# A change to a kernel

A Trainium2 kernel in raw Bass. Each change is traced through the code before it is run; then its result is given, and at the end why.

## The inputs

From the reference program:

~~~python
D_MODEL = 1024
BATCH = 1
SEQ = 1024
DEPTH = 1
HEAD_DIM = 64
SB_HEADS = 8
SB_WIDTH = SB_HEADS * HEAD_DIM
CONV_GROUPS = 4
CONV_WIDTH_CH = CONV_GROUPS * HEAD_DIM
MEM_HEADS = 4
MEM_WIDTH = MEM_HEADS * HEAD_DIM
MIX_WIDTH = SB_WIDTH + CONV_WIDTH_CH + MEM_WIDTH
N_MEM = 256
CONV_K = 3
SB_BLOCK = 128
EPS = 1e-6
SPLIT_POINTS = [
    SB_WIDTH,
    2 * SB_WIDTH,
    3 * SB_WIDTH,
    3 * SB_WIDTH + CONV_WIDTH_CH,
    3 * SB_WIDTH + 2 * CONV_WIDTH_CH,
    3 * SB_WIDTH + 3 * CONV_WIDTH_CH,
    3 * SB_WIDTH + 3 * CONV_WIDTH_CH + MEM_WIDTH,
]
PROJ_WIDTH = 3 * SB_WIDTH + 3 * CONV_WIDTH_CH + MEM_WIDTH + MIX_WIDTH
_first_inputs = first_inputs
_narrow_inputs = first_inputs
GRID_W = 64
CTX_LEN = 256
N_Q_HEADS = 8
N_KV_HEADS = 2
Q_GROUP = N_Q_HEADS // N_KV_HEADS
ATT_Q_W = N_Q_HEADS * HEAD_DIM
ATT_KV_W = N_KV_HEADS * HEAD_DIM
Q_BLOCK = 128
ROPE_THETA = 10000.0
ROPE_AXIS_DIM = HEAD_DIM // 2
HY_W = D_MODEL // 4
HY_ORDER = 2
HY_SHORT = 3
def setup_inputs(seed=0):
    out = dict(first_inputs(seed))
    for name, value in second_inputs(seed + 1).items():
        if name != "x":
            out[name + "_2"] = value
    for name, value in third_inputs(seed + 2).items():
        if name != "x":
            out[name + "_3"] = value
    return out
def setup_inputs(seed=0):
    import zlib
    import numpy as np
    out = dict(_drawn_inputs(seed))
    spreads = {}
    factors = {'ctx_2': 8.0,
     'c_ctx_2': 4.371,
     'norm1_g_2': 7.047,
     'norm2_g_2': 7.163,
     'q_gain_2': 8.0,
     'k_gain_2': 8.0,
     'hy_short_b_2': 8.0,
     'hy_f_b1_2': 7.163,
     'hy_f_b2_2': 6.294,
     'hy_f_freq_2': 8.0}
    for name, (base, spread) in spreads.items():
        noise = np.random.default_rng([zlib.crc32(name.encode()), seed]).standard_normal(out[name].shape)
        drawn = base * np.exp(spread * noise) if base else spread * noise
        out[name] = jnp.asarray(drawn.astype(out[name].dtype))
    for name, factor in factors.items():
        out[name] = (out[name] * factor).astype(out[name].dtype)
    return out
~~~

## The kernel

This version passes the check below. Parts that the changes do not touch are left out, as marked.

~~~python
from contextlib import ExitStack
import numpy as np
import concourse.bass as bass
from concourse import mybir
from concourse.bass import ds
F32 = mybir.dt.float32
I32 = mybir.dt.int32
U32 = mybir.dt.uint32
ALU = mybir.AluOpType
ACT = mybir.ActivationFunctionType
AX = mybir.AxisListType
P = 128
T = 1024
# ... lines 14 to 32 left out
    def sb(self, name, shape, dt=F32):
        return self.ctx.enter_context(self.nc.sbuf_tensor(f"{self.name}_{name}", shape, dt))
    def ps(self, name, shape):
        return self.ctx.enter_context(self.nc.psum_tensor(f"{self.name}_{name}", shape, F32))
    def sem(self, name):
        self.sems.append(self.nc.alloc_semaphore(f"{self.name}_{name}"))
        return self.sems[-1]
# ... lines 40 to 67 left out
        out_sb = [ph.sb(f"out{s}", [P, tokens]) for s in range(2)]
# ... lines 69 to 77 left out
        block = ph.block()
        @block.sync
        def _(sp):
            def load(i, s, m=P):
                sp.dma_start(w_sb[s][:, :, 0:m], w_view[:, :, ds((i * 2 + s) * P + w_col0, m)]).then_inc(w_loaded[s], 16)
# ... lines 83 to 97 left out
            def split(i, s, m=P, loop=False):
                dve.wait_ge(w_loaded[s], i * 16 + 16)
                if loop:
                    dve.wait_ge(acc_ready[s], i * NH)
                split_hi(nc, w_hi[s][:, :, 0:m], w_sb[s][:, :, 0:m]).then_inc(w_hi_ready[s], 1)
                dve.wait_ge(w_hi_ready[s], i + 1)
                nc.vector.tensor_tensor(w_lo[s][:, :, 0:m], w_sb[s][:, :, 0:m], w_hi[s][:, :, 0:m].bitcast(F32),
                                        ALU.subtract).then_inc(w_split[s], 1)
# ... lines 106 to 199 left out
        turned = [[ph.ps(f"turned{s}{b}", [P, 4, P]) for b in range(NB)] for s in range(2)]
# ... lines 201 to 203 left out
        block = ph.block()
        @block.sync
        def _(sp):
            def load(i, s):
                sp.dma_start(rows[s][:, :], src_dram[ds((i * 2 + s) * P, P), :]).then_inc(rows_loaded[s], 16)
# ... lines 209 to 227 left out
        def _(dve):
            for s in range(2):
                dve.sem_inc(copied[s], NB)
            with dve.Fori(0, pairs) as i:
                for s in range(2):
                    for b in range(NB):
                        dve.wait_ge(turned_ready[s], i * NB + (b + 1))
                        nc.vector.tensor_copy(dst[:, 4 * b:4 * b + 4, ds((i * 2 + s) * P, P)],
                                              turned[s][b][:, :, :]).then_inc(copied[s], 1)
# ... lines 237 to 240 left out
        turned = [[ph.ps(f"turned{s}{b}", [P, 4, P]) for b in range(NB)] for s in range(4)]
        rows_loaded, turned_ready = [ph.sem(f"rows_loaded{s}") for s in range(ROWS)], [ph.sem(f"turned_ready{b}") for b in range(NB)]
        copied = [ph.sem(f"copied{b}") for b in range(NB)]
        block = ph.block()
        @block.sync
        def _(sp):
            for s in range(ROWS):
                sp.dma_start(rows[s][:, :], src_dram[s * P:(s + 1) * P, :]).then_inc(rows_loaded[s], 16)
# ... lines 249 to 259 left out
        def _(dve):
            for s in range(NT):
                dve.wait_ge(turned_ready[0], s + 1)
                nc.vector.tensor_copy(dst[:, 0:4, s * P:(s + 1) * P], turned[s % 4][0][:, :, :]).then_inc(copied[0], 1)
            dve.wait_ge(copied[0], NT)
        @block.scalar
        def _(act):
            for s in range(NT):
                act.wait_ge(turned_ready[1], s + 1)
                nc.scalar.activation(dst[:, 4:8, s * P:(s + 1) * P], turned[s % 4][1][:, :, :], ACT.Copy).then_inc(copied[1], 1)
            act.wait_ge(copied[1], NT)
# ... lines 271 to 286 left out
        stored = ph.sem("stored")
        block = ph.block()
# ... lines 289 to 396 left out
def context_phase(nc, name, ident, ones, block_ones, rows_dram, g_norm, scale_cols, shift_cols, w_k, w_v, k_gain, k_out, v_out,
                  src, src_scale, final_g, gain, last_gain, inv, first_inv):
    NC, KC, NH = N_CTX, KD, T // HALF
# ... lines 400 to 409 left out
        ctx_log, ctx_inv, k_sq, k_log, k_inv, k_sb, v_sb = (ph.sb(n, [P, NC]) for n in ("ctx_log", "ctx_inv", "k_sq", "k_log", "k_inv", "k", "v"))
# ... lines 411 to 413 left out
        turned = [ph.ps(f"turned{b}", [P, 4, P]) for b in range(2)]
# ... lines 415 to 421 left out
        ctx_scaled, hi_ready, lo_ready = ph.sem("ctx_scaled"), ph.sem("hi_ready"), ph.sem("lo_ready")
# ... lines 423 to 428 left out
        stored = ph.sem("stored")
        block = ph.block()
# ... lines 431 to 606 left out
        out_sb = [ph.sb(f"out{s}", [P, T]) for s in range(2)]
# ... lines 608 to 615 left out
        block = ph.block()
# ... lines 617 to 622 left out
            def load(i, s, m=P):
                sp.dma_start(w_sb[s][:, :, 0:m], w_view[:, :, ds(col0(i, s, m), m)]).then_inc(w_loaded[s], 16)
# ... lines 625 to 639 left out
            def copy_out(i, s, m=P):
                act.wait_ge(out_free[s], i * 16 + 16)
                for h in range(NH):
                    act.wait_ge(acc_ready[s], i * NH + (h + 1))
                    nc.scalar.activation(out_sb[s][0:m, at(h)], acc[s][h][0:m, :], ACT.Copy).then_inc(copied[s], 1)
                act.wait_ge(copied[s], i * NH + 2 * NH)
                act.dma_start(out_dram[ds(col0(i, s, m), m), :], out_sb[s][0:m, :]).then_inc(out_free[s], 16)
# ... lines 647 to 697 left out
            def split(i, s, m=P):
                dve.wait_ge(w_loaded[s], i * 16 + 16)
                dve.wait_ge(acc_ready[s], i * NH)
                split_hi(nc, w_hi[s][:, :, 0:m], w_sb[s][:, :, 0:m]).then_inc(w_hi_ready[s], 1)
                dve.wait_ge(w_hi_ready[s], i + 1)
                nc.vector.tensor_tensor(w_lo[s][:, :, 0:m], w_sb[s][:, :, 0:m], w_hi[s][:, :, 0:m].bitcast(F32),
                                        ALU.subtract).then_inc(w_split[s], 1)
# ... lines 705 to 760 left out
        out_sb, sig = ([ph.sb(f"{n}{s}", [P, T]) for s in range(2)] for n in ("out", "sig"))
# ... lines 762 to 775 left out
        block = ph.block()
# ... lines 777 to 784 left out
            def load(i, s, m=P, gated=False):
                sp.dma_start(w_sb[s][:, :, 0:m], w_view[:, :, ds(col0(i, s, m, gated), m)]).then_inc(w_loaded[s], 16)
# ... lines 787 to 919 left out
            def split(i, s, m=P):
                dve.wait_ge(w_loaded[s], i * 16 + 16)
                dve.wait_ge(acc_ready[s], i * NH)
                split_hi(nc, w_hi[s][:, :, 0:m], w_sb[s][:, :, 0:m]).then_inc(w_hi_ready[s], 1)
                dve.wait_ge(w_hi_ready[s], i + 1)
                tt(w_lo[s][:, :, 0:m], w_sb[s][:, :, 0:m], w_hi[s][:, :, 0:m].bitcast(F32), ALU.subtract).then_inc(w_split[s], 1)
# ... lines 926 to 996 left out
def latent_attend_phase(nc, name, ident, causal, n_heads, q_rows, qr_rows, k_rows, kr_rows, v_rows, out_rows, scale, xT, x_spill):
    NQ = T // P
    NU = n_heads * NQ
    PROBS, STATS, AHEAD = 4, 4, 2
    SPLIT_AT = 2
    units = [(hd, i) for hd in range(n_heads) for i in range(NQ)]
    turns = [("v", 0, g) for g in range(2)]
    for j, (hd, i) in enumerate(units):
# ... lines 1005 to 1008 left out
    def turned_through(j):
        return turn_of["p", j, units[j][1] // 4] + 1
    with Phase(nc, name) as ph:
        q_raw, k_raw, r_raw, v_raw = ([ph.sb(f"{n}_raw{b}", [P, T]) for b in range(2)] for n in ("q", "k", "r", "v"))
        q_hi, q_lo, k_hi, k_lo, r_two = ([ph.sb(f"{n}{b}", [P, T], F32R) for b in range(2)] for n in ("q_hi", "q_lo", "k_hi", "k_lo", "r_two"))
        kr_hi, kr_lo = ph.sb("kr_hi", [P, T], F32R), ph.sb("kr_lo", [P, T], F32R)
        kr_raw = ph.sb("kr_raw", [P, T])
        v_sb = [ph.sb(f"v{b}", [P, NQ, P]) for b in range(2)]
# ... lines 1017 to 1020 left out
        out_sb = [ph.sb(f"out{b}", [P, 2 * P]) for b in range(2)]
        score_ps = [ph.ps(f"score{b}", [P, T]) for b in range(2)]
        turned = [ph.ps(f"turned{b}", [P, 4, P]) for b in range(2)]
        o_ps = [ph.ps(f"o{b}", [P, 2 * P]) for b in range(2)]
        q_loaded, k_loaded, r_loaded, v_loaded = ([ph.sem(f"{n}_loaded{b}") for b in range(2)] for n in ("q", "k", "r", "v"))
        kr_loaded, kr_hi_ready, kr_ready = ph.sem("kr_loaded"), ph.sem("kr_hi_ready"), ph.sem("kr_ready")
        hi_ready, split_done = ph.sem("hi_ready"), ph.sem("split_done")
        consts_ready, scored, top_ready, exp_ready = ph.sem("consts_ready"), ph.sem("scored"), ph.sem("top_ready"), ph.sem("exp_ready")
        inv_ready, probs_ready = ph.sem("inv_ready"), ph.sem("probs_ready")
        turned_ready, turned_copied, o_ready, o_copied = (ph.sem("turned_ready"), ph.sem("turned_copied"), ph.sem("o_ready"),
                                                          ph.sem("o_copied"))
        stored = [ph.sem(f"stored{b}") for b in range(2)]
        x_spilled = ph.sem("x_spilled")
        block = ph.block()
# ... lines 1035 to 1062 left out
        def _(pe):
            def score(j):
# ... lines 1065 to 1079 left out
                nc.tensor.matmul(score_ps[j % 2][:, t], eye[:, :], mask[:, :], start=False, stop=True,
                                 skip_group_check=True).then_inc(scored, 1)
# ... lines 1082 to 1094 left out
            def product(m):
# ... lines 1096 to 1099 left out
                for b in range(i + 2):
                    n0 = P if b == i + 1 else 0
# ... lines 1102 to 1121 left out
        def _(act):
# ... lines 1123 to 1140 left out
            def copy_turned(x):
# ... lines 1142 to 1148 left out
                bn, m, t0 = min(4, units[a][1] + 1 - 4 * g), a // 2, a % 2 * P
# ... lines 1150 to 1169 left out
        def _(dve):
# ... lines 1171 to 1191 left out
            def copy_out(m):
                dve.wait_ge(o_ready, m + 1)
                if m >= 2:
                    dve.wait_ge(stored[m % 2], 16 * (m // 2))
                nc.vector.tensor_copy(out_sb[m % 2][:, :], o_ps[m % 2][:, :]).then_inc(o_copied, 1)
# ... lines 1197 to 1214 left out
def head_attend_phase(nc, name, ident, ones, n_heads, per_kv, q_rows, k_rows, v_rows, out_rows, nk, scale, prefetch=()):
    NQ, NB = T // P, nk // P
    NT, NKV = n_heads * NQ, n_heads // per_kv
    NV = NKV // 2
    TURNS = [(b, min(4, NB - b)) for b in range(0, NB, 4)]
    NG = len(TURNS)
    PIECES = [(k0, min(HALF, nk - k0)) for k0 in range(0, nk, HALF)]
    NP = len(PIECES)
    RING = 5
    STATS, PROBS = 4, 3
    kv_step = [8 * per_kv * g - 6 for g in range(NKV)]
    with Phase(nc, name) as ph:
        q_raw = [ph.sb(f"q_raw{b}", [P, T]) for b in range(2)]
        q_two = [ph.sb(f"q_two{b}", [P, T], F32R) for b in range(2)]
        k_raw = [ph.sb(f"k_raw{g}", [P, nk]) for g in range(NKV)]
        k_hi = [ph.sb(f"k_hi{g}", [P, nk], F32R) for g in range(NKV)]
        k_lo = [ph.sb(f"k_lo{g}", [P, nk], F32R) for g in range(NKV)]
# ... lines 1232 to 1241 left out
        out_sb = [ph.sb(f"out{b}", [64, T]) for b in range(2)]
        pieces = ph.ps("pieces", [P, RING * HALF])
        piece_ps = [pieces[:, b * HALF:(b + 1) * HALF] for b in range(RING)]
        turned = [ph.ps(f"turned{b}", [P, 4, P]) for b in range(2)]
        o_ps = ph.ps("o", [P, HALF])
        k_loaded, v_loaded = [ph.sem(f"k_loaded{g}") for g in range(NKV)], [ph.sem(f"v_loaded{c}") for c in range(NV)]
        q_loaded = [ph.sem(f"q_loaded{b}") for b in range(2)]
# ... lines 1249 to 1251 left out
        piece_ready, piece_max, top_ready, piece_exp = (ph.sem("piece_ready"), ph.sem("piece_max"), ph.sem("top_ready"),
# ... lines 1253 to 1255 left out
        turned_ready, hi_ready, lo_ready = ph.sem("turned_ready"), ph.sem("hi_ready"), ph.sem("lo_ready")
        o_ready, o_lo_ready, o_sum_ready, o_done = (ph.sem("o_ready"), ph.sem("o_lo_ready"), ph.sem("o_sum_ready"),
                                                    ph.sem("o_done"))
        stored, prefetched = [ph.sem(f"stored{b}") for b in range(2)], ph.sem("prefetched")
        block = ph.block()
# ... lines 1261 to 1326 left out
        def _(pe):
# ... lines 1328 to 1340 left out
            def turn(j, g):
                b0, bn = TURNS[g]
# ... lines 1343 to 1350 left out
            def product(m, half):
# ... lines 1352 to 1366 left out
                if half == 1:
                    mm.then_inc(o_ready, 1)
# ... lines 1369 to 1393 left out
        def _(act):
            def split_k(g):
                act.wait_ge(k_loaded[g], 32)
                nc.scalar.activation(k_hi[g][:, :], k_raw[g][:, :], ACT.Copy, scale=scale).then_inc(k_hi_ready, 1)
            def split_v(c):
                for n, (b0, bn) in enumerate(TURNS):
                    x = c * NG + n
                    act.wait_ge(v_turned, x + 1)
                    for r in range(2):
                        src = piece_ps[x % RING][:, 0:bn * P].rearrange("p (b n) -> p b n", n=P)[:, :, 64 * r:64 * r + 64]
                        nc.scalar.activation(v_two[2 * c + r][:, b0:b0 + bn, 0:64], src, ACT.Copy).then_inc(v_hi_ready, 1)
# ... lines 1405 to 1412 left out
            def split(j, g):
                b0, bn = TURNS[g]
                x, m, t0 = j * NG + g, j // 2, j % 2 * P
                act.wait_ge(turned_ready, x + 1)
                if m >= 2 and j % 2 == 0 and g == 0:
                    act.wait_ge(o_ready, m - 1)
                nc.scalar.activation(pT_hi[m % 2][:, b0:b0 + bn, t0:t0 + P], turned[x % 2][:, 0:bn, :], ACT.Copy).then_inc(hi_ready, 1)
            def lower_half(m):
                act.wait_ge(o_ready, m + 1)
                nc.scalar.activation(o_lo[m % 2][:, :], o_ps[64:P, 0:2 * P], ACT.Copy).then_inc(o_lo_ready, 1)
# ... lines 1423 to 1440 left out
        def _(dve):
# ... lines 1442 to 1445 left out
            def split_v(c):
                for n, (b0, bn) in enumerate(TURNS):
                    x = c * NG + n
                    dve.wait_ge(v_hi_ready, 2 * x + 2)
                    for r in range(2):
                        src = piece_ps[x % RING][:, 0:bn * P].rearrange("p (b n) -> p b n", n=P)[:, :, 64 * r:64 * r + 64]
                        v2 = v_two[2 * c + r]
                        nc.vector.tensor_tensor(v2[:, b0:b0 + bn, 64:P], src, v2[:, b0:b0 + bn, 0:64].bitcast(F32),
                                                ALU.subtract).then_inc(v_ready, 1)
            def maximum(j):
                s = j % STATS
                rs = runs(j)
                for n, (run, k0, k1, x) in enumerate(rs):
                    dve.wait_ge(piece_ready, x)
# ... lines 1460 to 1479 left out
            def split(j, g):
                b0, bn = TURNS[g]
                x, m, t0 = j * NG + g, j // 2, j % 2 * P
                dve.wait_ge(hi_ready, x + 1)
                nc.vector.tensor_tensor(pT_lo[m % 2][:, b0:b0 + bn, t0:t0 + P], turned[x % 2][:, 0:bn, :],
                                        pT_hi[m % 2][:, b0:b0 + bn, t0:t0 + P].bitcast(F32), ALU.subtract).then_inc(lo_ready, 1)
            def join_halves(m):
                dve.wait_ge(o_lo_ready, m + 1)
                nc.vector.tensor_tensor(o_sum[m % 2][:, :], o_ps[0:64, 0:2 * P], o_lo[m % 2][:, :], ALU.add).then_inc(o_sum_ready, 1)
            def divide(m):
                hd = 2 * m // NQ
# ... lines 1491 to 1493 left out
                c0 = 2 * m % NQ * P
                nc.vector.tensor_tensor(out_sb[hd % 2][:, c0:c0 + 2 * P], o_ps[0:64, 2 * P:4 * P], o_sum[m % 2][:, :],
# ... lines 1496 to 1502 left out
            for j in range(NT + 3):
# ... lines 1504 to 1516 left out
                    split(j, 0)
                if j + 2 < NT:
                    join_maximum(j + 2)
# ... lines 1520 to 1571 stand in the diff
                    sp.dma_start(q_raw[b][64 * r:64 * r + 64, :], qT[hd * 64:hd * 64 + 64, :]).then_inc(q_loaded[b], 16)
            def load_v(c):
                if c >= 2:
# ... lines 1575 to 1599 stand in the diff
                    out = piece_ps[x % RING]
                    last = k0 + kn == (i + 1) * P
                    if x >= RING:
                        pe.wait_ge(take_ready, x - RING + 1)
                    nc.tensor.matmul(out[:, 0:kn], q, k_hi[b][:, k0:k0 + kn], start=True, stop=False, skip_group_check=True)
                    mm = nc.tensor.matmul(out[:, 0:kn], q, k_lo[b][:, k0:k0 + kn], start=False, stop=True, skip_group_check=True)
                    if last:
                        mm = nc.tensor.matmul(out[:, kn - P:kn], mask[:, :], eye[:, :], start=False, stop=True, skip_group_check=True)
                    mm.then_inc(piece_ready, 1)
            def turn(x):
                kind, a, g = turns[x]
                if x >= 2:
                    pe.wait_ge(turned_copied, x - 1)
# ... lines 1613 to 1615 left out
                else:
                    pe.wait_ge(weights_ready, a + 1)
                    src, blocks = take[a % SIG], range(4 * g, min(4 * g + 4, units[a][1] + 1))
# ... lines 1619 to 1634 stand in the diff
            turn(1)
            for j in range(3):
                score(j)
            x = 2
            for j in range(NU):
                if j + 3 < NU:
                    score(j + 3)
# ... lines 1642 to 1660 stand in the diff
                if j >= SIG:
                    act.wait_ge(turned_ready, turned_through(j - SIG))
                for sign, out, ready in ((-1.0, stay[j % STAY], stay_ready), (1.0, take[j % SIG], take_ready)):
                    for x in range(pieces_to[j], pieces_to[j + 1]):
                        _, k0, kn = pieces[x]
                        if sign < 0:
                            act.wait_ge(piece_ready, x + 1)
                        nc.scalar.activation(out[:, k0:k0 + kn], piece_ps[x % RING][:, 0:kn], ACT.Sigmoid,
                                             scale=sign * 64 ** -0.5).then_inc(ready, 1)
            def copy_turned(x):
                kind, a, g = turns[x]
# ... lines 1672 to 1714 stand in the diff
            nc.vector.memset(ones[:, :], 1.0).then_inc(consts_ready, 1)
            for b in range(POST):
                nc.vector.memset(later[b][:, T:T + 1], 1.0).then_inc(consts_ready, 1)
            dve.wait_ge(consts_ready, 3 + POST)
            split(0)
            split(1)
            for j, (hd, i) in enumerate(units):
                b, nk = j % SIG, (i + 1) * P
                dve.wait_ge(stay_ready, pieces_to[j + 1])
                after = later[j % POST]
                first = T - nk
                nc.vector.tensor_tensor_scan(out=after[:, T - 1:(first - 1 if first else None):-1], data0=stay[j % STAY][:, nk - 1::-1],
                                             data1=ones[:, 0:nk], initial=1.0, op0=ALU.mult, op1=ALU.mult).then_inc(later_ready, 1)
# ... lines 1728 to 1739 stand in the diff
        block = ph.block()
        @block.sync
        def _(sp):
            for dst, src in pairs:
                sp.dma_start(dst, src).then_inc(loaded, 16)
            sp.wait_ge(loaded, 16 * len(pairs))
# ... lines 1746 to 1748 left out
        mm = nc.tensor.matmul(acc, silu[:, :, c], w[:, c, :], start=(c == 0), stop=(c == KD - 1))
# ... lines 1750 to 1754 left out
def conv_modulation_phase(nc, name, ident, u, gate_before, gate_after, taps_w, taps_b, y, c_rows, b_mod, w_mod, silu, bias, cols, n_steps):
    w_view = w_mod.rearrange("(c p) n -> p c n", p=P)
    NB, RING = b_mod.shape[1] // P, 3
# ... lines 1758 to 1760 left out
        before, after, acc = ([ph.sb(f"{n}{s}", [P, T]) for s in range(2)] for n in ("before", "after", "acc"))
        vec_rows, sig = ph.sb("vec_rows", [NB + 2 * KD, P]), ph.sb("sig", [P, 2 * KD])
        w = [ph.sb(f"w{s}", [P, KD, HALF]) for s in range(RING)]
        turned = ph.ps("turned", [P, NB + 2 * KD])
# ... lines 1765 to 1772 left out
        block = ph.block()
# ... lines 1774 to 1812 left out
        def _(act):
            act.wait_ge(vec_turned, 1)
            nc.scalar.activation(sig[:, :], turned[:, NB:], ACT.Sigmoid).then_inc(sig_ready, 1)
# ... lines 1816 to 1851 left out
def query_key_phase(nc, name, ident, block_ones, rot, src_rows, q_gain, k_gain, cos_d, sin_d, dst_rows, copies, w_mod, silu, bias, cols, first, n_steps):
    NQ = len(src_rows)
    NU, RING = 2 * NQ, 3
# ... lines 1855 to 1858 left out
    with Phase(nc, name) as ph:
# ... lines 1860 to 1868 left out
        x_loaded, w_loaded = [ph.sem(f"x_loaded{n}") for n in range(NQ)], [ph.sem(f"w_loaded{s}") for s in range(RING)]
        gains_loaded, tables_loaded, copied, stored = ph.sem("gains_loaded"), ph.sem("tables_loaded"), ph.sem("copied"), ph.sem("stored")
# ... lines 1871 to 1875 left out
        block = ph.block()
# ... lines 1877 to 1879 left out
        def _(sp):
# ... lines 1881 to 1905 left out
            sp.wait_ge(stored, 16 * NQ)
# ... lines 1907 to 1963 left out
        def _(dve):
# ... lines 1965 to 1999 left out
            c0 = 4 * first
# ... lines 2001 to 2010 left out
        moved_ready, parts_ready, out_ready, stored = ph.sem("moved_ready"), ph.sem("parts_ready"), ph.sem("out_ready"), ph.sem("stored")
        block = ph.block()
        @block.tensor
        def _(pe):
            for j, (n, c, h) in enumerate(steps):
                if j >= 2:
                    pe.wait_ge(parts_ready, 2 * (j - 1))
                nc.tensor.matmul(moved[j % 2][:, :], rot[:, :], src[:, c, h * HALF:(h + 1) * HALF], start=True,
                                 stop=True).then_inc(moved_ready, 1)
# ... lines 2020 to 2031 left out
        def _(sp):
            for n in range(len(chunks)):
                sp.wait_ge(out_ready, 2 * n + 2)
                rows = dst_rows[n]
                sp.dma_start(rows, out[n][0:rows.shape[0], :]).then_inc(stored, 16)
            sp.wait_ge(stored, 16 * len(chunks))
# ... lines 2038 to 2041 left out
    for _ in range(2):
# ... lines 2043 to 2059 left out
def hyena_filter_phase(nc, name, ident, ones, featsT, w1, b1, w2, b2, w3, freq, decay, bias, rows, taps_w, taps_b, short, tables, table_hi,
                       table_lo, delta, gain, gain_cols, xT, x_spill, w_mod, silu, mod_bias, cols, first):
    F, E = w1.shape[1], w1.shape[0]
    NT, NC, NJ = T // P, rows.shape[0] // P, 8
# ... lines 2064 to 2068 left out
    with Phase(nc, name) as ph:
# ... lines 2070 to 2073 left out
        turns = ph.sb("turns", [F, T])
# ... lines 2075 to 2090 left out
        loaded, pre_ready, done, hidden_ready = ph.sem("loaded"), ph.sem("pre_ready"), ph.sem("done"), ph.sem("hidden_ready")
# ... lines 2092 to 2101 left out
        block = ph.block()
        @block.sync
        def _(sp):
# ... lines 2105 to 2115 left out
            def load_mod(n):
                if n >= 2:
                    sp.wait_ge(mod_used, n - 1)
                c0 = first * HALF + n * 2 * P
# ... lines 2120 to 2311 left out
        def _(pool):
            for j in range(NJ):
                n, b = j // 2, 2 * (j % 2)
                pool.wait_ge(raw_hi, j + 1)
                nc.gpsimd.tensor_tensor(table_lo[n][:, b:b + 2, :], raw[j % 4][:, :, :], table_hi[n][:, b:b + 2, :].bitcast(F32),
                                        ALU.subtract).then_inc(raw_lo, 1)
            pool.wait_ge(raw_lo, NJ)
def hyena_spectrum_phase(nc, name, ident, short, tables, table_hi, table_lo, delta, gain, gain_cols, xT, x_spill, hy):
    W, C, NU = HALF, 256, 4
# ... lines 2321 to 2348 left out
        x_back, stored = ph.sem("x_back"), ph.sem("stored")
        block = ph.block()
# ... lines 2351 to 2531 left out
        def _(pool):
            for n in range(2):
                for k in range(NU):
                    pool.wait_ge(back_hi_ready, NU * n + k + 1)
                    nc.gpsimd.tensor_tensor(back_lo[n][:, k, :], work[:, k, :], back_hi[n][:, k, :].bitcast(F32),
                                            ALU.subtract).then_inc(back_ready, 1)
# ... lines 2538 to 2630 left out
    W, NU = HALF, 4
    chunks = [(1 - j // NU, j % NU) for j in range(2 * NU)]
    NJ, RING = len(chunks), 4
# ... lines 2634 to 2640 left out
        odd_sb, out_sb = ph.sb("odd", [P, 2, W]), ph.sb("out", [P, 2, T])
# ... lines 2642 to 2648 left out
        summed, odd_copied, out_ready, stored = ph.sem("summed"), ph.sem("odd_copied"), ph.sem("out_ready"), ph.sem("stored")
        block = ph.block()
# ... lines 2651 to 2740 left out
        def _(pool):
            for j in range(NJ):
                pool.wait_ge(tab_hi_ready, j + 1)
                nc.gpsimd.tensor_tensor(tab_lo[j % 3][:, 1, :], raw[j % RING][:, 1, :], tab_hi[j % 3][:, 1, :].bitcast(F32),
                                        ALU.subtract).then_inc(sin_lo_ready, 1)
def merge_out_phase(nc, name, branches, w_branch, gate_rows, w_out, gain, xT):
# ... lines 2747 to 2752 left out
    NBR = len(branches)
# ... lines 2754 to 2762 left out
        gate = [ph.sb(f"gate{s}", [P, NBR, W]) for s in range(2)]
# ... lines 2764 to 2775 left out
        block = ph.block()
# ... lines 2777 to 2972 left out
    group_of = [g for g, (chunks, _) in enumerate(groups) for c in chunks]
# ... lines 2974 to 2993 left out
        block = ph.block()
# ... lines 2995 to 3162 left out
        def _(pool):
            for n in range(NT):
                pool.wait_ge(w_hi_ready, n + 1)
                nc.gpsimd.tensor_tensor(w_lo[n][:, :, :], w_raw[n % 2][:, :, :], w_hi[n][:, :, :].bitcast(F32), ALU.subtract).then_inc(w_lo_ready, 1)
# ... lines 3167 to 3177 left out
        turned = [ph.ps(f"turned{b}", [P, 4, P]) for b in range(2)]
        spare = [ph.ps(f"spare{b}", [P, 4, P]) for b in range(2)]
        cross = [x[0:4 * E, :, :] for x in turned + spare]
        picked = logits[:, :, :].rearrange("p t e -> p (t e)")[:, 0:4 * E].rearrange("p (e n) -> p e n", n=4)
        logitsT_ready, logitsT_copied, logits_ready, done = (ph.sem("logitsT_ready"), ph.sem("logitsT_copied"), ph.sem("logits_ready"),
                                                             ph.sem("done"))
        exp_ready, aff_ready, affT_ready = ph.sem("exp_ready"), ph.sem("aff_ready"), ph.sem("affT_ready")
        slot_ready, slotT_ready, stored = ph.sem("slot_ready"), ph.sem("slotT_ready"), [ph.sem(f"stored{b}") for b in range(2)]
# ... lines 3186 to 3194 left out
        turned_ready, turned_copied, x_stored = ph.sem("turned_ready"), ph.sem("turned_copied"), ph.sem("x_stored")
        block = ph.block()
        @block.sync
        def _(sp):
            sp.dma_start(x_spill, xT[:, :, :]).then_inc(x_stored, 16)
            for t in range(NT):
                sp.wait_ge(turned_copied, 2 * t + 2)
                sp.dma_start(h_dram[t * P:(t + 1) * P, :], h_rows[t % 2][:, :]).then_inc(stored[t % 2], 16)
            for b in range(2):
                sp.wait_ge(stored[b], 16 * (NT // 2))
            sp.wait_ge(x_stored, 16)
# ... lines 3206 to 3314 left out
    CH, RING, HIS = 24, 8, 4
# ... lines 3316 to 3330 left out
        turned, x_turned = ph.ps("turned", [P, 4, P]), ph.ps("x_turned", [P, 4, P])
        y_ps = [ph.ps(f"y_ps{h}", [P, HALF]) for h in range(2)]
        loaded = [ph.sem(f"loaded{r}") for r in range(RING)]
        chunks_used, hi_ready = ph.sem("chunks_used"), ph.sem("hi_ready")
# ... lines 3335 to 3342 left out
        block = ph.block()
# ... lines 3344 to 3436 left out
            def split(e, n):
                act.wait_ge(loaded[n % RING], e * (16 * PER_SLOT) + 16 * (n // RING + 1))
                act.wait_ge(chunks_used, used(e, n - HIS + 1))
                nc.scalar.activation(w_hi[n % HIS][:, :, :], ring[n % RING], ACT.Copy).then_inc(hi_ready, 1)
# ... lines 3441 to 3487 left out
            def split(e, n):
                dve.wait_ge(hi_ready, e * CH + (n + 1))
                nc.vector.tensor_tensor(w_lo[n % HIS][:, :, :], ring[n % RING], w_hi[n % HIS][:, :, :].bitcast(F32),
                                        ALU.subtract).then_inc(lo_ready, 1)
# ... lines 3492 to 3496 left out
            def product(e, f):
                h = f % 2
                dve.wait_ge(sig_ready, e * NF + (f + 1))
                if f >= 2:
                    dve.wait_ge(turned_ready, e * NF + (f - 1))
                nc.vector.tensor_tensor(act_sb[h][:, :], gate_ps[h][:, :], sig[h][:, :], ALU.mult).then_inc(prod_ready, 1)
# ... lines 3503 to 3572 left out
        turned = [[ph.ps(f"turned{s}{b}", [P, 4, P]) for b in range(2)] for s in range(2)]
        loaded = [ph.sem(f"loaded{s}") for s in range(2)]
        turned_ready, added = ph.sem("turned_ready"), ph.sem("added")
        block = ph.block()
        @block.sync
        def _(sp):
            for t in range(NT):
                if t >= 2:
                    sp.wait_ge(turned_ready, 2 * (t - 1))
                sp.dma_start(rows[t % 2][:, :], src_dram[t * P:(t + 1) * P, :]).then_inc(loaded[t % 2], 16)
# ... lines 3583 to 3594 left out
        def _(dve):
            for t in range(NT):
                for f in range(KD):
                    dve.wait_ge(turned_ready, 2 * t + f // 4 + 1)
                    out = x[:, f, t * P:(t + 1) * P]
                    nc.vector.scalar_tensor_tensor(out=out, in0=turned[t % 2][f // 4][:, f % 4, :], scalar=gain[:, f:f + 1],
                                                   in1=out, op0=ALU.mult, op1=ALU.add).then_inc(added, 1)
# ... lines 3602 to 3605 left out
    units = [(g, h) for g in range(2) for h in range(2)]
# ... lines 3607 to 3612 left out
    RING, ACC = 4, 4
# ... lines 3614 to 3621 left out
        rope, turned = ([ph.sb(f"{n}{i}", [P, T]) for i in range(3)] for n in ("rope", "turned"))
        pos = ph.sb("pos", [P, T], I32)
        posf, sin, cos, turns = (ph.sb(n, [P, T]) for n in ("posf", "sin", "cos", "turns"))
# ... lines 3625 to 3634 left out
        scaled, hi_ready, lo_ready = ph.sem("scaled"), ph.sem("hi_ready"), ph.sem("lo_ready")
        wkv_hi_ready, wq_hi_ready, wkv_ready, wq_ready = (ph.sem("wkv_hi_ready"), ph.sem("wq_hi_ready"), ph.sem("wkv_ready"), ph.sem("wq_ready"))
        acc_ready, copied = ph.sem("acc_ready"), ph.sem("copied")
        stored = [ph.sem(f"stored{s}") for s in range(RING)]
# ... lines 3639 to 3876 left out
            def load(n, c):
                i = slot[n, c]
                if i >= RING:
                    sp.wait_ge(shifted, i - RING + 1)
                sp.dma_start(raw[i % RING][:, 1:], p_rows(first[n] + c)).then_inc(loaded[i % RING], 16)
# ... lines 3882 to 4075 left out
def recurrence_front_phase(nc, name, ident, masks_dram, al_rho, beta_d, kappa_d, v_d, br_all, wa_all, gy_all, system_d, inverse_d, spare):
    NP, N = RC, CHUNK
# ... lines 4078 to 4154 left out
        def _(pool):
            for tile in be_bd + bd:
                nc.gpsimd.memset(tile, 0.0).then_inc(zeroed, 1)
# ... lines 4158 to 4280 left out
def recurrence_back_phase(nc, name, ident, al_rho, ends, br_all, wa_all, gy_all, inverse_d, y_dram, ahead_pairs):
    NP, N = RC, CHUNK
# ... lines 4283 to 4327 left out
        def _(pool):
            for s in range(2):
                nc.gpsimd.memset(ux_bd[s][:, :, :], 0.0).then_inc(ux_zeroed, 1)
# ... lines 4331 to 4437 left out
def last_phase(nc, name, ident, ones, block_ones, mix_rows, wkv_rows, gate_rows, bonus, ln_g, ln_b, w_dram, post_g, xT, x_spill, out_dram, ahead):
    HC, NT, W = 4, KD, HALF
    with Phase(nc, name) as ph:
# ... lines 4441 to 4443 left out
        gate = [ahead[:, HC + c, :] for c in range(HC)]
# ... lines 4445 to 4448 left out
        out_sb = ph.sb("out", [P, NT, W])
# ... lines 4450 to 4476 left out
        def _(sp):
# ... lines 4478 to 4514 left out
            for i, (h, t, d) in enumerate(items):
                sp.wait_ge(joined, i + 1)
                t0 = h * W + t * P
# ... lines 4518 to 4697 left out
        def _(dve):
# ... lines 4699 to 4703 left out
            def gate_mix(h, c):
# ... lines 4705 to 4707 left out
                tt(mix[c][:, :], mix[c][:, :], gate[c][:, :], ALU.mult).then_inc(mix_ready, 1)
# ... lines 4709 to 4720 left out
            def gate_wkv(h, r):
# ... lines 4722 to 4724 left out
                tt(mix[HC + r][:, :], mix[HC + r][:, :], gate[r][:, :], ALU.mult).then_inc(wkv_ready, 1)
# ... lines 4726 to 4784 left out
        def _(pool):
            for n in range(NT):
                pool.wait_ge(w_hi_ready, n + 1)
                nc.gpsimd.tensor_tensor(w_lo[n][:, :, :], w_raw[n % 4], w_hi[n][:, :, :].bitcast(F32), ALU.subtract).then_inc(w_lo_ready, 1)
SB_W, CONV_W, MEM_W = 512, 256, 256
Q1, K1, V1 = 0, SB_W, 2 * SB_W
U1 = 3 * SB_W
# ... lines 4792 to 4813 left out
def first_block(nc, A, C, M, xT):
# ... lines 4815 to 4818 left out
    all_chunks = [(list(range(KD)), D)]
    first_turn_phase(nc, "b1_turn", ident, A["x"][0], xT)
    late_norm_gemm_phase(nc, "b1_in", ones, xT, A["w_in"][0], W1, A["g_in"][0], p, gate_pair=GATE1 // (2 * P))
    with Phase(nc, "b1") as b1:
        y, gate = b1.sb("y", [P, KD, T]), b1.sb("gate", [P, KD, HALF])
        with Phase(nc, "b1m") as m:
            memT = m.sb("memT", [P, KD, N_MEM])
            transpose_phase(nc, "mem_turn", ident, A["mem"][0], memT, N_MEM)
# ... lines 4827 to 4833 stand in the diff
                              M["silu"], M["bias"], M["cols"], MOD_STEPS[0])
        head_attend_phase(nc, "mem", ident, ones, MEM_W // 64, 1, lambda h: p[QM1 + h * 64:QM1 + h * 64 + 64, :],
                          lambda g: mem_kv[g * 64:g * 64 + 64, :], lambda c: mem_kv[MEM_W + c * P:MEM_W + (c + 1) * P, :],
                          lambda h: y[64 * (h % 2):64 * (h % 2) + 64, 6 + h // 2, :], N_MEM, 64 ** -0.5,
                          prefetch=[(gate[:, c, :], p[GATE1 + c * P:GATE1 + (c + 1) * P, 0:HALF]) for c in range(KD)])
        mix_phase(nc, "b1_out", ones, y, gate, lambda c: p[GATE1 + c * P:GATE1 + (c + 1) * P, :],
                  [([0, 1, 2, 3], SB_W), ([4, 5], CONV_W), ([6, 7], MEM_W)],
                  [A["g_sb_out"][0][0:2 * P], A["g_sb_out"][0][2 * P:], A["g_conv_out"][0], A["g_mem_out"][0]], A["w_out"][0], xT)
def second_block(nc, A, C, M, xT):
# ... lines 4843 to 4848 left out
    all_chunks = [(list(range(KD)), D)]
# ... lines 4850 to 4894 left out
def third_block(nc, A, C, xT, out):
# ... lines 4896 to 4898 left out
    all_chunks = [(list(range(KD)), D)]
# ... lines 4900 to 4946 left out
def constants():
# ... lines 4948 to 4955 left out
    squares = dict(ident=row == col, ones=np.ones((P, P)), neg_ones=-np.ones((P, P)), strict=row < col,
                   neg_future=np.where(row < col, 0, -1e30), neg_upper=-(row >= col).astype(f),
# ... lines 4958 to 4999 left out
~~~

## The check

Each version is built for the chip and then run in the instruction-level simulator with its race detector on. The run must end, and the outputs must be finite and agree with the reference within bounds. A version can fail by a data race, a semaphore race, a deadlock, NaN or inf, wrong values, a read of memory that it has not written, or a refusal by the build. The simulator fills memory that was never written with NaN and refuses most reads of bytes that still belong to an earlier tile. The race detector takes semaphore waits and drains, with what follows from them, as order. Queue order serves between TensorE's matmuls and transposes, except in the row-tile case below; on another engine it does not order a compute instruction's write after an earlier compute instruction's read, whatever the distance. It also counts as data races, when nothing orders them, two engines on one PSUM bank and 32-partition quadrant, reads included; two matmuls from different row tiles of one tiling mode into one bank and quadrant; and two Pool instructions in which different Q7 cores both read or both write the same 16 partitions, the cores being counted from each operand's start partition. A wait on an engine's compute instruction covers its earlier compute instructions. Most reads of SBUF or PSUM bytes last written under another tensor's name are refused, padding included.

## Change 1, to the kernel above

~~~diff
--- before.py
+++ after.py
@@ -1520,52 +1520,60 @@
                 if j < NT:
                     for g in range(1, NG):
                         split(j, g)
-def stick_phase(nc, name, ident, neg_future, qT, kT, vT, out_rows, n_heads):
+def stick_phase(nc, name, ident, neg_future, qT, kT, vT, y, spare, n_heads):
     NQ = T // P
-    NU, PAIRS = n_heads * NQ, n_heads // 2
-    RING, SIG, STAY, POST = 4, 4, 3, 2
-    SPLIT_AT = 3
-    units = [(hd, i) for hd in range(n_heads) for i in range(NQ)]
+    PAIRS = n_heads // 2
+    PER = 2 * NQ
+    NU = PAIRS * PER
+    RING, SIG, STAY, POST, TURNED, HEADS = 4, 4, 3, 2, 3, 4
+    V_AT = (5, 9)
+    units = []
+    for p in range(PAIRS):
+        order = list(range(NQ)) if p % 2 == 0 else list(range(NQ))[::-1]
+        for i in order:
+            units += [(2 * p, i), (2 * p + 1, NQ - 1 - i)]
     pieces = [(j, k0, min(HALF, (i + 1) * P - k0)) for j, (hd, i) in enumerate(units) for k0 in range(0, (i + 1) * P, HALF)]
     pieces_to = [sum(p[0] < j for p in pieces) for j in range(NU + 1)]
     turns = [("v", 0, g) for g in range(2)]
     for j, (hd, i) in enumerate(units):
         turns += [("w", j, g) for g in range(i // 4 + 1)]
-        if hd % 2 == 1 and i == 0 and hd + 1 < n_heads:
-            turns += [("v", hd // 2 + 1, g) for g in range(2)]
+        if j % PER in V_AT and hd // 2 + 1 < PAIRS:
+            turns += [("v", hd // 2 + 1, V_AT.index(j % PER))]
     turn_of = {t: x for x, t in enumerate(turns)}
     def turned_through(j):
         return turn_of["w", j, units[j][1] // 4] + 1
+    def group_of(j):
+        return j // 4
     with Phase(nc, name) as ph:
-        q_raw, k_raw = ([ph.sb(f"{n}_raw{b}", [P, T]) for b in range(2)] for n in ("q", "k"))
-        q_two, k_hi, k_lo = ([ph.sb(f"{n}{b}", [P, T], F32R) for b in range(2)] for n in ("q_two", "k_hi", "k_lo"))
+        q_raw, k_raw = ([spare[:, 4 * n + 2 * b:4 * n + 2 * b + 2, :].rearrange("p a t -> p (a t)") for b in range(2)] for n in range(2))
+        take = [y[:, NQ // 2 + b, :] for b in range(SIG)]
+        q_two, k_hi, k_lo = ([ph.sb(f"{n}{b}", [P, T], F32R) for b in range(HEADS)] for n in ("q_two", "k_hi", "k_lo"))
         v_raw = [ph.sb(f"v_raw{b}", [P, T]) for b in range(2)]
         v_sb = [ph.sb(f"v{b}", [P, NQ, P]) for b in range(2)]
         eye, mask = ph.sb("eye", [P, P], F32R), ph.sb("mask", [P, P], F32R)
         ones = ph.sb("ones", [P, T])
         stay = [ph.sb(f"stay{b}", [P, T]) for b in range(STAY)]
-        take = [ph.sb(f"take{b}", [P, T]) for b in range(SIG)]
         later = [ph.sb(f"later{b}", [P, T + 1]) for b in range(POST)]
-        wT = [ph.sb(f"wT{b}", [P, NQ, 2 * P]) for b in range(2)]
-        out_sb = [ph.sb(f"out{b}", [64, T]) for b in range(2)]
+        wT = [ph.sb(f"wT{b}", [P, NQ, P]) for b in range(TURNED)]
         piece_ps = [ph.ps(f"piece{b}", [P, HALF]) for b in range(RING)]
         turned = [ph.ps(f"turned{b}", [P, 4, P]) for b in range(2)]
-        o_ps = [ph.ps(f"o{b}", [64, 2 * P]) for b in range(2)]
+        o_ps = [ph.ps(f"o{b}", [P, 2, 2 * P]) for b in range(2)]
         q_loaded, k_loaded, v_loaded = ([ph.sem(f"{n}_loaded{b}") for b in range(2)] for n in ("q", "k", "v"))
-        hi_ready, split_done = ph.sem("hi_ready"), ph.sem("split_done")
+        hi_ready, split_done, pool_split = ph.sem("hi_ready"), ph.sem("split_done"), ph.sem("pool_split")
         consts_ready, piece_ready = ph.sem("consts_ready"), ph.sem("piece_ready")
         stay_ready, take_ready, later_ready, weights_ready = (ph.sem("stay_ready"), ph.sem("take_ready"), ph.sem("later_ready"),
                                                               ph.sem("weights_ready"))
         turned_ready, turned_copied, o_ready, o_copied = (ph.sem("turned_ready"), ph.sem("turned_copied"), ph.sem("o_ready"),
                                                           ph.sem("o_copied"))
-        stored = [ph.sem(f"stored{b}") for b in range(2)]
         block = ph.block()
         @block.sync
         def _(sp):
             def load(hd):
                 b = hd % 2
-                if hd >= 2:
+                if hd in (2, 3):
                     sp.wait_ge(split_done, 2 * (hd - 1))
+                elif hd >= 4:
+                    sp.wait_ge(pool_split, 4 * (hd - 3))
                 for r in range(2):
                     sp.dma_start(k_raw[b][64 * r:64 * r + 64, :], kT[hd * 64:hd * 64 + 64, :]).then_inc(k_loaded[b], 16)
                 for r in range(2):
@@ -1575,25 +1583,40 @@
                     sp.wait_ge(turned_ready, turn_of["v", c - 2, 1] + 1)
                 sp.dma_start(v_raw[c % 2][:, :], vT[c * P:(c + 1) * P, :]).then_inc(v_loaded[c % 2], 16)
             load(0)
+            load(1)
             load_v(0)
-            load(1)
             load_v(1)
-            for hd in range(n_heads):
-                if hd + 2 < n_heads:
-                    load(hd + 2)
-                    if hd % 2 == 1 and hd // 2 + 2 < PAIRS:
-                        load_v(hd // 2 + 2)
-                sp.wait_ge(o_copied, NQ // 2 * (hd + 1))
-                sp.dma_start(out_rows(hd), out_sb[hd % 2][:, :]).then_inc(stored[hd % 2], 16)
-            for b in range(2):
-                sp.wait_ge(stored[b], 16 * (n_heads // 2))
+            for p in range(1, PAIRS):
+                load(2 * p)
+                load(2 * p + 1)
+                if p + 1 < PAIRS:
+                    load_v(p + 1)
+        @block.gpsimd
+        def _(pool):
+            for hd in range(2, n_heads):
+                b, r, done = hd % HEADS, hd % 2, 4 * (hd - 2)
+                if hd >= HEADS:
+                    pool.wait_ge(piece_ready, pieces_to[PER * (hd // 2 - 1)])
+                pool.wait_ge(k_loaded[r], 32 * (hd // 2 + 1))
+                nc.gpsimd.tensor_copy(k_hi[b][:, :], k_raw[r][:, :]).then_inc(pool_split, 1)
+                pool.wait_ge(pool_split, done + 1)
+                nc.gpsimd.tensor_tensor(k_lo[b][:, :], k_raw[r][:, :], k_hi[b][:, :].bitcast(F32), ALU.subtract).then_inc(pool_split, 1)
+                pool.wait_ge(q_loaded[r], 32 * (hd // 2 + 1))
+                nc.gpsimd.tensor_copy(q_two[b][:, :], q_raw[r][:, :]).then_inc(pool_split, 1)
+                pool.wait_ge(pool_split, done + 3)
+                nc.gpsimd.tensor_tensor(q_two[b][64:P, :], q_raw[r][64:P, :], q_two[b][64:P, :].bitcast(F32),
+                                        ALU.subtract).then_inc(pool_split, 1)
+                pool.wait_ge(pool_split, done + 4)
         @block.tensor
         def _(pe):
             def score(j):
                 hd, i = units[j]
-                b = hd % 2
-                if i == 0:
-                    pe.wait_ge(split_done, 2 * hd + 2)
+                b = hd % HEADS
+                if j % PER < 2:
+                    if hd < 2:
+                        pe.wait_ge(split_done, 2 * hd + 2)
+                    else:
+                        pe.wait_ge(pool_split, 4 * (hd - 1))
                 q = q_two[b][:, i * P:(i + 1) * P]
                 for x in range(pieces_to[j], pieces_to[j + 1]):
                     _, k0, kn = pieces[x]
@@ -1619,16 +1642,15 @@
                 for b in blocks:
                     tr = nc.tensor.transpose(turned[x % 2][:, b - 4 * g, :], src[:, b * P:(b + 1) * P], ident[:, :])
                 tr.then_inc(turned_ready, 1)
-            def product(m):
-                hd, i = units[2 * m]
-                pe.wait_ge(turned_copied, turned_through(2 * m + 1))
-                if m >= 2:
-                    pe.wait_ge(o_copied, m - 1)
-                v = v_sb[hd // 2 % 2]
-                for b in range(i + 2):
-                    n0 = P if b == i + 1 else 0
-                    mm = nc.tensor.matmul(o_ps[m % 2][:, n0:], v[:, b, 64 * (hd % 2):64 * (hd % 2) + 64], wT[m % 2][:, b, n0:],
-                                          start=(b == 0), stop=(b == i + 1), skip_group_check=True)
+            def product(j):
+                hd, i = units[j]
+                pe.wait_ge(turned_copied, turned_through(j))
+                if j % 4 < 2 and j >= 8:
+                    pe.wait_ge(o_copied, 2 * group_of(j) - 3 + j % 2)
+                out = o_ps[group_of(j) % 2][:, j % 2, i % 2 * P:(i % 2 + 1) * P]
+                for b in range(i + 1):
+                    mm = nc.tensor.matmul(out, v_sb[hd // 2 % 2][:, b, :], wT[j % TURNED][:, b, :], start=(b == 0), stop=(b == i),
+                                          skip_group_check=True)
                 mm.then_inc(o_ready, 1)
             pe.wait_ge(consts_ready, 2)
             turn(0)
@@ -1642,19 +1664,17 @@
                 while x < len(turns) and (turns[x][0] == "v" or turns[x][1] <= j):
                     turn(x)
                     x += 1
-                if j >= 3 and j % 2 == 1:
-                    product((j - 3) // 2)
-            product(NU // 2 - 1)
+                if j >= 2:
+                    product(j - 2)
+            product(NU - 2)
+            product(NU - 1)
         @block.scalar
         def _(act):
             def split(hd):
-                b = hd % 2
-                if hd >= 2:
-                    act.wait_ge(piece_ready, pieces_to[NQ * (hd - 1)])
-                act.wait_ge(k_loaded[b], 32 * (hd // 2 + 1))
-                nc.scalar.activation(k_hi[b][:, :], k_raw[b][:, :], ACT.Copy).then_inc(hi_ready, 1)
-                act.wait_ge(q_loaded[b], 32 * (hd // 2 + 1))
-                nc.scalar.activation(q_two[b][:, :], q_raw[b][:, :], ACT.Copy).then_inc(hi_ready, 1)
+                act.wait_ge(k_loaded[hd], 32)
+                nc.scalar.activation(k_hi[hd][:, :], k_raw[hd][:, :], ACT.Copy).then_inc(hi_ready, 1)
+                act.wait_ge(q_loaded[hd], 32)
+                nc.scalar.activation(q_two[hd][:, :], q_raw[hd][:, :], ACT.Copy).then_inc(hi_ready, 1)
             def sigmoids(j):
                 if j >= STAY:
                     act.wait_ge(later_ready, j - STAY + 1)
@@ -1672,43 +1692,38 @@
                 act.wait_ge(turned_ready, x + 1)
                 if kind == "v":
                     if a >= 2:
-                        act.wait_ge(o_ready, NQ * (a - 1))
+                        act.wait_ge(o_ready, PER * (a - 1))
                     nc.scalar.activation(v_sb[a % 2][:, 4 * g:4 * g + 4, :], turned[x % 2][:, :, :], ACT.Copy).then_inc(turned_copied, 1)
                     return
-                bn, m, t0 = min(4, units[a][1] + 1 - 4 * g), a // 2, a % 2 * P
-                if m >= 2 and t0 == 0 and g == 0:
-                    act.wait_ge(o_ready, m - 1)
-                nc.scalar.activation(wT[m % 2][:, 4 * g:4 * g + bn, t0:t0 + P], turned[x % 2][:, 0:bn, :], ACT.Copy).then_inc(turned_copied, 1)
+                bn = min(4, units[a][1] + 1 - 4 * g)
+                if a >= TURNED and g == 0:
+                    act.wait_ge(o_ready, a - TURNED + 1)
+                nc.scalar.activation(wT[a % TURNED][:, 4 * g:4 * g + bn, :], turned[x % 2][:, 0:bn, :], ACT.Copy).then_inc(turned_copied, 1)
             split(0)
+            split(1)
             copy_turned(0)
             copy_turned(1)
-            split(1)
             sigmoids(0)
             sigmoids(1)
             x = 2
             for j in range(NU):
                 if j + 2 < NU:
                     sigmoids(j + 2)
-                if units[j][1] == SPLIT_AT and 1 <= units[j][0] < n_heads - 1:
-                    split(units[j][0] + 1)
                 while x < len(turns) and (turns[x][0] == "v" or turns[x][1] <= j):
                     copy_turned(x)
                     x += 1
         @block.vector
         def _(dve):
-            def copy_out(m):
-                hd = 2 * m // NQ
-                c0 = 2 * m % NQ * P
-                dve.wait_ge(o_ready, m + 1)
-                if hd >= 2:
-                    dve.wait_ge(stored[hd % 2], 16 * (hd // 2))
-                nc.vector.tensor_copy(out_sb[hd % 2][:, c0:c0 + 2 * P], o_ps[m % 2][:, :]).then_inc(o_copied, 1)
+            def copy_out(j):
+                hd, i = units[j]
+                r, c0 = slice(64 * (hd % 2), 64 * (hd % 2) + 64), i // 2 * 2 * P
+                dve.wait_ge(o_ready, j + 1)
+                nc.vector.tensor_copy(y[r, hd // 2, c0:c0 + 2 * P], o_ps[group_of(j) % 2][r, j % 2, :]).then_inc(o_copied, 1)
             def split(hd):
-                b = hd % 2
                 dve.wait_ge(hi_ready, 2 * hd + 1)
-                nc.vector.tensor_tensor(k_lo[b][:, :], k_raw[b][:, :], k_hi[b][:, :].bitcast(F32), ALU.subtract).then_inc(split_done, 1)
+                nc.vector.tensor_tensor(k_lo[hd][:, :], k_raw[hd][:, :], k_hi[hd][:, :].bitcast(F32), ALU.subtract).then_inc(split_done, 1)
                 dve.wait_ge(hi_ready, 2 * hd + 2)
-                nc.vector.tensor_tensor(q_two[b][64:P, :], q_raw[b][64:P, :], q_two[b][64:P, :].bitcast(F32),
+                nc.vector.tensor_tensor(q_two[hd][64:P, :], q_raw[hd][64:P, :], q_two[hd][64:P, :].bitcast(F32),
                                         ALU.subtract).then_inc(split_done, 1)
             nc.vector.tensor_copy(eye[:, :], ident[:, :]).then_inc(consts_ready, 1)
             nc.vector.tensor_copy(mask[:, :], neg_future[:, :]).then_inc(consts_ready, 1)
@@ -1728,12 +1743,11 @@
                 dve.wait_ge(take_ready, pieces_to[j + 1])
                 dve.wait_ge(later_ready, j + 1)
                 nc.vector.tensor_tensor(take[b][:, 0:nk], take[b][:, 0:nk], after[:, first + 1:T + 1], ALU.mult).then_inc(weights_ready, 1)
-                if i == SPLIT_AT and 1 <= hd < n_heads - 1:
-                    split(hd + 1)
-                if j >= 5 and j % 2 == 1:
-                    copy_out((j - 5) // 2)
-            for m in range(NU // 2 - 2, NU // 2):
-                copy_out(m)
+                if j >= 4 and (j - 4) % 4 >= 2:
+                    copy_out(j - 4)
+            for j in range(NU - 2, NU):
+                copy_out(j)
+            dve.wait_ge(o_copied, NU // 2)
 def load_phase(nc, name, pairs):
     with Phase(nc, name) as ph:
         loaded = ph.sem("loaded")
@@ -4827,7 +4841,7 @@
             norm_phase(nc, "mem_norm", ones, memT, memT, all_chunks, pieces(A["g_mem"][0]), tokens=N_MEM)
             gemm_phase(nc, "mem_kv", memT, A["w_mem_kv"][0], D, 0, 2 * MEM_W, tokens=N_MEM, out_dram=mem_kv)
         stick_phase(nc, "stick", ident, C["neg_future"], p[Q1:Q1 + SB_W, :], p[K1:K1 + SB_W, :], p[V1:V1 + SB_W, :],
-                    lambda h: y[64 * (h % 2):64 * (h % 2) + 64, h // 2, :], SB_W // 64)
+                    y, gate, SB_W // 64)
         at = lambda row0: (lambda c: p[row0 + c * P:row0 + (c + 1) * P, :])
         conv_modulation_phase(nc, "conv", ident, lambda c: at(U1)(c), lambda c: at(C1)(c), lambda c: at(B1)(c), A["conv_w"][0], A["conv_b"][0],
                               y[:, SB_W // P:SB_W // P + 2, :], [A["c_2"][0], A["c_ctx_2"]], A["b_mod_2"], A["w_mod_2"][0],
~~~

### Trace

1. Hunks in order.
- Signature: `out_rows` becomes `y, spare`. Units are interleaved per head pair: PAIRS=4, PER=16, NU=64. The V turns move to `V_AT`.
- Buffers: `q_raw`/`k_raw` become views of `spare` (`gate`, [P,8,512]). `take` becomes `y[:,4..7,:]`. `q_two,k_hi,k_lo` go from 2 to 4 copies. `wT` becomes three [P,8,P]. `out_sb` and `stored` are gone. `o_ps` becomes [P,2,256].
- SP: load waits and order change, and there are no output stores. A new Pool block splits heads 2..7 through `pool_split`.
- PE `score`: slot hd%4 and a new wait. `product(j)` is per unit, writes `o_ps[j//4%2][:, j%2, ...]`, and is issued at trip j+2.
- ACT: `split` only for heads 0 and 1; `wT` slot a%3. DVE: `copy_out(j)` goes straight into `y`; final `o_copied` wait.
- Caller passes `y, gate`.

2. Units. Pair 0 gives (0,0),(1,7),(0,1),(1,6),(0,2),(1,5),(0,3),(1,4)... Pair 1 gives (2,7),(3,0),(2,6),(3,1)... Group g holds units 4g..4g+3. Even-numbered units go to half 0 of the bank and odd-numbered units to half 1. Units 0 and 2 fill blocks 0 and 1 of head 0; units 1 and 3 fill blocks 7 and 6 of head 1. `c0 = i//2*2*P` gives 0 for unit 2 and 768 for unit 3. Units 16 and 18 (blocks 7, 6 of head 2) give 768. The index arithmetic holds.

3. Space. SBUF: the operand copies add 6 x 4 = 24 KiB. Removed are raw 16, take 16, out 8, and wT goes from 16 to 12 KiB, so usage falls. PSUM: 4 piece banks + 2 turned + 2 `o_ps` at 2x256x4 = 2048 bytes = 8 banks. It fits.

4. Raw views. `spare[:, 4n+2b : 4n+2b+2, :]` covers indices 0-1, 2-3, 4-5, 6-7, each 1024 contiguous floats, disjoint. They are DMA-written under the `gate` name before any read. `take` occupies y 4..7 and outputs occupy y 0..3, also disjoint. Every `take` read follows its `take_ready`. The `gate` prefetch belongs to the later mem phase.

5. Load waits. Heads 2 and 3 wait `split_done` 2 and 4, which head 0 and head 1 reach on DVE; each second subtraction follows the ACT copies by `hi_ready`. Heads 4..7 wait `pool_split` 4, 8, 12, 16, the ends of heads 2..5 on Pool. For head 4, Pool waits `k_loaded[0]` >= 96: three heads x 32, and earlier loads are complete before the next is issued. This closes.

6. Pool. Can head 4 overwrite slot 0 while scores of head 0 read it? `pe` must reach `piece_ready` >= `pieces_to[16]`, all scores of pair 0. For heads 6 and 7 it is `pieces_to[32]`. The PE wait for head 2 is `4*(1)=4` and for head 3 it is 8, at units 16 and 17, the `j % PER < 2` trips. Each Pool read of a Pool result has a wait: `done+1`, `done+3`. The in-place subtraction on partitions 64..127 has equal start partitions, so within it each core reads and writes the same rows; the waits for `done+3` and `done+4` order it against the copies that start at partition 0. Both operands are SBUF. No fault.

7. Deadlock over `wT`. ACT copying unit a waits `o_ready` a-2, meaning product(a-3), which PE issues at trip a-1, before turn of a at trip a. Product(a-3) needs copies of unit a-3 only. V turns for pair 2 come after unit 21's turns and need `o_ready` 16; product(15) is at trip 17. V raw reload for c=2 waits the turn of v0, already early. `load_v(3)` waits turns of v1, after unit 9. No cycle appears.

8. `take` reuse: sigmoids(j) waits `turned_ready` through j-4, and PE turned that at trip j-4. Score(j+3) at trip j waits for older sigmoids of ring slots, as before, and ACT is at sigmoids(j+2) after copying unit j-1. No cycle.

9. `o_ps` accumulation. Each product runs its blocks with start at b=0, stop at b=i, one group at a time. By the Trainium skill's PSUM page a first matmul clears bits over the bank but not data, so the finished half-bank partner keeps its values. Values are right.

10. `o_ps` reuse across groups. Product(4g) waits `o_copied` >= 2g-3, only the first copy of group g-2, while it writes all 128 partitions: could the second copy, rows 64..127, still be reading? That copy is copy_out(4g-5), issued at DVE step 4g-1. Product(4g) follows turn of unit 4g+2, which waits `weights_ready` >= 4g+3, from DVE step 4g+2. A wait on that instruction covers the earlier copy. Even for g=2: copy_out(3) at step 7, product(8) after `weights_ready` 11. This closes.

11. `o_ps` within a group. Stationary is now `v_sb[...][:, b, :]`, 128 columns, so each product writes partitions 0..127 of its bank. copy_out runs for j%4 of 2 and 3. copy_out(2) waits `o_ready` >= 3 and reads `o_ps[0][0:64, 0, :]`. Product(3) writes `o_ps[0][:, 1, 0:128]`: the same 2 KiB bank, partitions 0..127. Is there an order between them?
Copy after product: copy_out(2) would need `o_ready` 4; it asks for 3. It sits at DVE step 6, whose other waits on another engine are `stay_ready` and `take_ready` for unit 6. Those come from sigmoids(6) in ACT trip 4, preceded by copies of units up to 3, needing at most `o_ready` 1 and turns of PE trip 3. Product(3) is at PE trip 5. Nothing reaches it.
Product after copy: product(3) waits only `turned_copied`; its `o_copied` wait is skipped because 3 % 4 is not below 2. PE trip 5 has waited `weights_ready` 6, which is DVE step 5, before the copy at step 6. Nothing reaches it either.
The two are unordered. They are in quadrants 0 and 1 of one bank, in different columns.

12. Last trip. `product(NU - 2)` and `product(NU - 1)` stand back to back. copy_out(62) is released at `o_ready` 63, just as product(63) starts, on bank 1, partitions 0..63 shared. Unit 63 is (7,7): eight matmuls, so overlap in time is expected there. copy_out(63) waits 64 and is clean. The Trainium skill's PSUM page says columns do not help: the same bank and quadrant on two engines collide, reads included.

13. Remaining: the `o_copied` final wait is 32, matching 2 copies x 16 groups. `split` indices for heads 0 and 1 match `k_loaded[hd]` 32.

14. Weighing. Copies, slots and space close. The one open item is the even-head copy_out against the odd-head product in the same `o_ps` bank, present in every group from copy_out(2)/product(3) onward. The written values would still be right, so the forecast is a race report for a PSUM bank conflict between PE and DVE.

Verdict before the run: it fails with a data race (chance of passing: 5 in 100).

### Result

The version failed with a data race.

~~~text
PsumBankConflict: PSUM bank conflict (core 0): PE WRITE(stick_o0) and the earlier DVE READ(stick_o0) both use PSUM bank 6, partitions 0-31, and nothing orders them: the earlier instruction is DVE instruction #216 and engine PE is only synchronized with DVE instructions through #213.
Prior Instruction I-3374 : DVE TensorCopy wait:S[stick_o_ready]>=3 out=[dt.float32@b1_y_set:[[8192, 64], [1, 256]]] in=[dt.float32@stick_o0_set:[[512, 64], [1, 256]]]  update:S[stick_o_copied]++1
Current Instruction I-1493 :  PE Matmult wait:S[stick_turned_copied]>=8 out=[dt.float32@stick_o0_set+256:[[512, 128], [1, 128]]] in=[dt.float32@stick_wT0_set:[[1024, 128], [1, 128]], dt.float32@stick_v0_set:[[1024, 128], [1, 128]]] start_tensor_calc=True stop_tensor_calc=False tile_size=(128, 128) tile_position=(0, 0) 
~~~

## Trying a fix

Step 11 found it: the DVE copy waiting `S[stick_o_ready]>=3` is `copy_out(2)`, and the PE matmul at `stick_o0_set+256` opens `product(3)`. Both copies must wait for the group's fourth product, `4 * group_of(j) + 4`; that also covers step 12's last trip.

~~~diff
--- before.py
+++ after.py
@@ -1718,5 +1718,5 @@
                 hd, i = units[j]
                 r, c0 = slice(64 * (hd % 2), 64 * (hd % 2) + 64), i // 2 * 2 * P
-                dve.wait_ge(o_ready, j + 1)
+                dve.wait_ge(o_ready, 4 * group_of(j) + 4)
                 nc.vector.tensor_copy(y[r, hd // 2, c0:c0 + 2 * P], o_ps[group_of(j) % 2][r, j % 2, :]).then_inc(o_copied, 1)
             def split(hd):
~~~

Every even-head copy now follows the odd-head product in its bank; reuse stays ordered by `weights_ready`. The risk is deadlock: `copy_out(4g+2)` at DVE step 4g+6 needs product(4g+3), PE trip 4g+5, which needs DVE only through step 4g+5. The last group needs 64, and exactly 64 products increment `o_ready`. No cycle appears; a hidden second fault remains possible, though none shows in the printed lines. Chance of passing: 87 in 100.

The patched version passed the check.

The pass confirms that the later `o_ready` wait ends the conflict and that none of the feared deadlocks arises; the patched version was not run on a chip. It cures the fault and keeps the whole change. It gives up the overlap of the even-head copy with the group's last product. Holding that product back with an `o_copied` wait would be another place, which no run tested.

## Why change 1 failed

The deciding rule is the check's: two engines on one PSUM bank and 32-partition quadrant need an order between them, reads included. The Trainium skill's PSUM page agrees, disjoint columns included.

Before the change, `copy_out(m)` waited for the product that filled its whole tile, and `product(m)` waited on `o_copied` before the tile was reused. No other product wrote that tile while it was being read.

On a chip, by the PSUM page, accesses that overlap in time would raise `PSUM_COLLISION` and mostly give the reader wrong data.

The trace in hindsight. Step 11 decided it, with the missing order shown in both directions. Step 12's last-trip overlap is the same fault at the end; the message shows only the first group, and the patched version's wait for 64 removes it.

Step 14's "The written values would still be right" is false for trn2: by the PSUM page a colliding reader mostly gets wrong data, so what the copy writes into `y` could be wrong.

Step 10's closure recounts correctly and needed no edit: the copy stands at DVE step 4g-1, and the product comes after `weights_ready` 4g+3. Step 7's "needs copies of unit a-3 only" leaves out the `o_copied` wait of each group's first two products, from product(8) on. The copies that this wait counts stand at DVE steps 4g-2 and 4g-1, before the `weights_ready` waits that PE has already passed, so step 7's conclusion stands. The passing run clears, for the simulator, the doubts on Pool splits, slot reuse and deadlock in steps 5 to 8.

To carry over. When one PSUM bank is divided by columns, check that any two accesses to it from different engines that touch a common 32-partition quadrant are ordered, reads included, because bank and quadrant decide a conflict and columns do not.
